# A change to a kernel

A Trainium2 kernel in raw Bass. Each change is traced through the code before it is run; then its result is given, and at the end why.

## The inputs

From the reference program:

~~~python
D_MODEL = 1024
BATCH = 1
SEQ = 256
DEPTH = 2
CHUNK = 64
N_MIXERS = 2
N_POOL_LAYERS = (DEPTH + 1) // 2
N_ATTN_LAYERS = DEPTH // 2
RMS_EPS = 1e-6
POOL_WINDOWS = (2, 4, 8, 16)
POOL_GROUPS = len(POOL_WINDOWS)
POOL_GW = D_MODEL // POOL_GROUPS
N_HEADS = 8
HEAD_DIM = 64
D_ATTN = N_HEADS * 2 * HEAD_DIM
Q_BLOCK = 128
ATTN_SCALE = HEAD_DIM ** -0.5
SUBLN_EPS = 1e-5
NEG_INF = -1e30
N_GROUPS = 4
EXPERTS_PER_GROUP = 8
N_EXPERTS = N_GROUPS * EXPERTS_PER_GROUP
TOP_K = 2
D_EXPERT = 512
DISPATCH_BLOCK = 256
kernel_name = "hybrid_pool_diffattn_hiermoe"
_drawn_inputs = setup_inputs
def setup_inputs(seed: int = 0) -> dict:
    key = jax.random.key(seed)
    ks = jax.random.split(key, 24)
    f32 = jnp.float32
    D = D_MODEL
    def nrm(k, shape, scale):
        return jax.random.normal(k, shape, f32) * scale
    return {
        "x": nrm(ks[0], (BATCH, SEQ, D), 1.0),
        "norm_mix_g": 1.0 + nrm(ks[1], (DEPTH, D), 0.02),
        "norm_ffn_g": 1.0 + nrm(ks[2], (DEPTH, D), 0.02),
        "pool_w": nrm(ks[3], (N_POOL_LAYERS, POOL_GROUPS, POOL_GW, POOL_GW), POOL_GW ** -0.5),
        "pool_scale": 1.0 + nrm(ks[4], (N_POOL_LAYERS, D), 0.02),
        "attn_wq": nrm(ks[5], (N_ATTN_LAYERS, D, D_ATTN), D ** -0.5),
        "attn_wk": nrm(ks[6], (N_ATTN_LAYERS, D, D_ATTN), D ** -0.5),
        "attn_wv": nrm(ks[7], (N_ATTN_LAYERS, D, D_ATTN), D ** -0.5),
        "attn_wo": nrm(ks[8], (N_ATTN_LAYERS, D_ATTN, D), D_ATTN ** -0.5),
        "attn_lq1": nrm(ks[9], (N_ATTN_LAYERS, HEAD_DIM), 0.1),
        "attn_lk1": nrm(ks[10], (N_ATTN_LAYERS, HEAD_DIM), 0.1),
        "attn_lq2": nrm(ks[11], (N_ATTN_LAYERS, HEAD_DIM), 0.1),
        "attn_lk2": nrm(ks[12], (N_ATTN_LAYERS, HEAD_DIM), 0.1),
        "attn_subln_g": 1.0 + nrm(ks[13], (N_ATTN_LAYERS, 2 * HEAD_DIM), 0.02),
        "moe_wg": nrm(ks[14], (DEPTH, D, N_GROUPS), D ** -0.5),
        "moe_bg": nrm(ks[15], (DEPTH, N_GROUPS), 0.01),
        "moe_we": nrm(ks[16], (DEPTH, D, N_EXPERTS), D ** -0.5),
        "moe_be": nrm(ks[17], (DEPTH, N_EXPERTS), 0.01),
        "moe_w1": nrm(ks[18], (DEPTH, N_EXPERTS, D, D_EXPERT), D ** -0.5),
        "moe_w3": nrm(ks[19], (DEPTH, N_EXPERTS, D, D_EXPERT), D ** -0.5),
        "moe_w2": nrm(ks[20], (DEPTH, N_EXPERTS, D_EXPERT, D), D_EXPERT ** -0.5),
        "final_g": 1.0 + nrm(ks[21], (D,), 0.02),
    }
def setup_inputs(seed=0):
    import zlib
    import numpy as np
    out = dict(_drawn_inputs(seed))
    spreads = {}
    factors = {'attn_lq1': 5.111,
     'attn_lk1': 8.0,
     'attn_subln_g': 10.373,
     'moe_bg': 9.282,
     'moe_be': 3.298,
     'final_g': 7.547,
     'attn_lq2': 8.0,
     'attn_lk2': 8.0}
    for name, (base, spread) in spreads.items():
        noise = np.random.default_rng([zlib.crc32(name.encode()), seed]).standard_normal(out[name].shape)
        drawn = base * np.exp(spread * noise) if base else spread * noise
        out[name] = __import__('jax').numpy.asarray(drawn.astype(out[name].dtype))
    for name, factor in factors.items():
        out[name] = (out[name] * factor).astype(out[name].dtype)
    return out
~~~

## The kernel

This version passes the check below. Parts that the changes do not touch are left out, as marked.

~~~python
import math
from contextlib import ExitStack
import numpy as np
import concourse.bass as bass
from concourse import mybir
F32 = mybir.dt.float32
I32 = mybir.dt.int32
ALU = mybir.AluOpType
ACT = mybir.ActivationFunctionType
AX = mybir.AxisListType.X
P = 128
S, D = 256, 1024
TH = S // P
KT = D // P
NH, HD = 8, 64
NG, EPG = 4, 8
NE = NG * EPG
F = 512
JT = F // P
SB = 32
NB = 2
CAP = SB * NB
PASSES = S // CAP
E4 = P // SB
# ... lines 25 to 29 left out
NGRP = NE // E4
# ... lines 31 to 35 left out
WINDOWS = (2, 4, 8, 16)
RMS_EPS, SUB_EPS = 1e-6, 1e-5
BIG = 1024.0
PEN = 1e30
LAM_INIT = 0.8 - 0.6 * math.exp(-0.3)
LW = P + S
# ... lines 42 to 53 stand in the diff
def shape_constants():
    c = np.zeros((P, C_ALL), np.float32)
    i = np.arange(P)
    c[:, C_ID:C_ID + P] = np.eye(P)
    c[:, C_U:C_U + P] = i[:, None] < i[None, :]
    c[:, C_ONE:C_ONE + P] = 1.0
    for half, at, keys in ((0, 0, P), (1, P, S)):
        q, k = i[:, None] + half * P, np.arange(keys)[None, :]
        c[:, C_DIST + at:C_DIST + at + keys] = np.where(k // 64 <= q // 64, np.abs(q - k), 1e33)
    c[:, C_IOTA:C_IOTA + CAP] = np.arange(CAP) + 1
    c[:, C_PLACE:C_PLACE + NE] = np.arange(NE) - BIG
    c[:, C_GROUP:C_GROUP + NE] = np.arange(NE) // EPG - BIG
    for g, win in enumerate(WINDOWS):
        t = np.arange(S)
# ... lines 68 to 75 stand in the diff
    with ExitStack() as ctx:
        def sb(name, shape, dt=F32):
            return ctx.enter_context(nc.sbuf_tensor(name, shape, dt))
        def sem(name):
            return ctx.enter_context(nc.semaphore(name))
        ring = sb("ring", [P, RING, CH])
        x_sb = sb("x_sb", [P, TH, D])
        h_sb = sb("h_sb", [P, TH, D])
        hT = sb("hT", [P, KT, S])
        late = sb("late", [P, 2048])
        spare = sb("spare", [P, CH])
        gain = late[:, 0:D]
        gcol = sb("gcol", [P, 3, KT])
        rrow = late[:, D:D + 2 * S].rearrange("p (a s) -> p a s", a=2)
        cst = sb("cst", [P, C_BAND])
        work = sb("work", [P, 6144])
        work2 = sb("work2", [P, 2304])
        wr = sb("wr", [P, 2, KT, NR])
        rb = sb("rb", [P, 2, NR])
# ... lines 95 to 97 left out
        W = sb("W", [P, TH, NE])
# ... lines 99 to 108 left out
        ssq, mean_x, root_x, newt_x = (small[:, c:c + 2] for c in (0, 2, 4, 6))
# ... lines 110 to 112 left out
        we_raw = work[:, 3584:4096].rearrange("p (l n) -> p l n", l=2)
        wg_raw = work2[:, 0:64].rearrange("p (l n) -> p l n", l=2)
        band = work[:, 0:len(WINDOWS) * BW]
# ... lines 116 to 130 left out
        onehot = work2[:, 0:1024].rearrange("p (u t b e s) -> p u t b e s", u=2, t=TH, b=NB, e=E4)
        gated = work2[:, 1024:1536].rearrange("p (t b e s) -> p t b e s", t=TH, b=NB, e=E4)
# ... lines 133 to 135 left out
        ps = ctx.enter_context(nc.psum_tensor("ps", [P, 8, 512], F32))
        acc = ps[:, 0:4, :].rearrange("p (t n) w -> p t n w", t=TH)
# ... lines 138 to 140 left out
        EARLY = (0, 1, 2, 3)
        LOGITS, RANKS = (5, 7), (6, 5)
# ... lines 143 to 149 left out
        s_c, s_band, s_pw, s_wraw, s_rb, s_lam = (sem(n) for n in ("s_c", "s_band", "s_pw", "s_wraw", "s_rb", "s_lam"))
# ... lines 151 to 153 left out
        gain_in, gcol_in = sem("gain_in"), sem("gcol_in")
# ... lines 155 to 158 left out
        s_wave, s_go, s_xa = sem("s_wave"), sem("s_go"), sem("s_xa")
# ... lines 160 to 165 left out
        s_x2 = sem("s_x2")
        s_h = sem("s_h")
        s_r = sem("s_r")
# ... lines 169 to 171 left out
        s_tr = sem("s_tr")
# ... lines 173 to 195 left out
        main = moe_sems("m")
# ... lines 197 to 217 left out
        def _(sp):
            def load(slot, src, signal):
# ... lines 220 to 222 left out
                sp.dma_start(dst, src).then_inc(signal, 16)
            def load_half(layer, c, half, signal):
                cols = slice(2048 * half, 2048 * half + 2048)
                sp.dma_start(ring[:, c % RING, cols], chunk_parts(layer, c // CPE, c % CPE)[:, cols]).then_inc(signal, 16)
            def row(dst, src):
                return sp.dma_start(dst, src.to_broadcast([P] + list(src.shape[1:])))
            for r, g in enumerate((norm_mix_g[0:1, :], pool_scale[0:1, :])):
                sp.dma_start(rows[32 * r:32 * r + 1, :], g).then_inc(s_rows, 16)
            for t in range(TH):
# ... lines 232 to 245 stand in the diff
            for layer in range(2):
                if layer == 1:
                    sp.dma_start(spare[:, :], chunk_parts(1, 1, CPE - 1)).then_inc(s_spare, 16)
                for slot in range(RING):
                    if layer == 1 and slot == RING - 2:
                        sp.wait_ge(s_o, NH)
                        sp.dma_start(aside[1], w2_aside[:, 2048:4096]).then_inc(s_aside, 16)
                        sp.wait_ge(s_os, NH)
                        sp.dma_start(late[:, :], chunk_parts(1, 2, CPE - 1)[:, 2048:4096]).then_inc(s_late, 16)
                    if layer == 1:
# ... lines 256 to 261 stand in the diff
                steady = CPE * BODY
                def stream(it, c):
                    e, j = divmod(c - RING, CPE)
                    sp.wait_ge(used[j], it * BODY + (layer * NE + e + 1))
                    load(c % RING, chunk_parts(layer, it * BODY + c // CPE, c % CPE), loaded[c % RING])
                for c in range(RING, steady):
                    if layer == 1 and c == LATE_C:
                        sp.wait_ge(s_half, 1)
                        load_half(1, c, 0, loaded[c % RING])
                        load_half(1, c + 1, 0, s_early)
                    elif layer == 1 and c == LATE_C + 1:
                        sp.wait_ge(used[1], NE + 1)
                        load_half(1, c, 1, loaded[c % RING])
                    elif c == LAST_C:
                        sp.wait_ge(used[(c - RING) % CPE], layer * NE + (c - RING) // CPE + 1)
                        load_half(layer, c, 0, s_first)
                        sp.wait_ge(used[(c + 1 - RING) % CPE], layer * NE + (c + 1 - RING) // CPE + 1)
# ... lines 279 to 281 left out
                        sp.wait_ge(used[(c + 2 - RING) % CPE], layer * NE + (c + 2 - RING) // CPE + 1)
# ... lines 283 to 286 left out
                if layer == 1:
                    row(gain[:, :], final_g.rearrange("(a d) -> a d", a=1)).then_inc(gain_in, 16)
                fb = more[layer]
                sp.wait_ge(s_route, layer + 1)
                most = sp.value_load(cnt[0:1, NE + NGRP:NE + NGRP + 1], min_val=0, max_val=S)
                with sp.If(most > CAP):
                    sp.wait_ge(main["y"], NE * (layer + 1))
                    with sp.Fori(0, PASSES - 1) as m:
                        with sp.If(most > CAP * m + CAP):
                            with sp.Fori(0, NE) as e:
# ... lines 297 to 299 left out
                                sp.wait_ge(fb["y"], n + 1)
                                sp.sem_inc(fb["passed"], 1)
                if layer == 0:
                    for c in range(ACH):
                        e, j = divmod(CPE * NE - RING + c, CPE)
                        sp.wait_ge(used[j], e + 1)
                        load(c, attn_parts(c), loaded[c])
                    for i, w in enumerate((lq1, lk1, lq2, lk2)):
                        row(lam4[:, i, :], w[0:1, :]).then_inc(s_lam, 16)
# ... lines 309 to 315 stand in the diff
        @block.gpsimd
        def _(pool):
            pool.wait_ge(s_wraw, 32)
            for layer in range(2):
                pool.tensor_copy(wr[:, layer, :, 0:NG], wg_raw[:, layer, :].rearrange("p (k n) -> p k n", k=KT)).then_inc(s_wr, 1)
                pool.tensor_copy(wr[:, layer, :, NG:NR], we_raw[:, layer, :].rearrange("p (k n) -> p k n", k=KT)).then_inc(s_wr, 1)
        @block.tensor
        def _(pe):
            def transposes(number, t):
                pe.wait_ge(s_x2, 2 * number + t + 1)
                if number == 1:
                    pe.wait_ge(s_xa, t + 1)
                for k in range(KT):
                    mm = pe.transpose(ps[:, 2 * t + k // 4, (k % 4) * P:(k % 4 + 1) * P],
                                      x_sb[:, t, :].rearrange("p (q k) -> p k q", k=KT)[:, k, :], ident)
                    if k % 4 == 3:
                        mm.then_inc(s_tr, 1)
            def keep_clock(products, bank):
                for _ in range(products):
                    pe.matmul(ps[:, bank, :], zero, cst[:, 0:512], start=True, stop=True)
            def broadcast(r, bank):
                p = slice(32 * r, 32 * r + 1)
                for i in range(2):
                    mm = pe.matmul(ps[:, bank + i, :], ones_row[p, :], rows[p, 512 * i:512 * (i + 1)], start=True, stop=True)
                mm.then_inc(s_bc, 1)
            def wait_hT(number, t):
                pe.wait_ge(s_hT[0], 2 * number + t + 1)
                pe.wait_ge(s_hT[1], min(2 * number + t + 1, 5))
            def logits_of(layer, number, t):
                wait_hT(number, t)
                for k in range(KT):
                    mm = pe.matmul(ps[:, LOGITS[t], 0:NR], hT[:, k, t * P:(t + 1) * P],
                                   wr[:, layer, k, :], start=(k == 0), stop=(k == KT - 1))
                mm.then_inc(s_lg, 1)
            def ranks(layer, t):
                pe.wait_ge(s_A, 2 * layer + t + 1)
                if t > 0:
                    pe.matmul(ps[:, RANKS[t], 0:NE], ones, A[:, 0, :], start=True, stop=False)
                pe.matmul(ps[:, RANKS[t], 0:NE], upper, A[:, t, :], start=(t == 0), stop=True).then_inc(s_rk, 1)
            def token_counts():
                pe.matmul(ps[:, RANKS[0], 0:NE], ones, A[:, 0, :], start=True, stop=False)
                pe.matmul(ps[:, RANKS[0], 0:NE], ones, A[:, 1, :], start=False, stop=True).then_inc(s_count, 1)
            def gather(signal, u, r, bank=4, cols=slice(0, NB * P)):
                for q in range(KPR):
                    kt = KPR * r + q
                    for t in range(TH):
                        mm = pe.matmul(xg_ps(bank)[:, q, cols], h_sb[:, t, kt * P:(kt + 1) * P],
                                       onehot[:, u, t].rearrange("p b e s -> p (b e s)")[:, cols],
                                       start=(t == 0), stop=(t == TH - 1))
                mm.then_inc(signal, 1)
# ... lines 366 to 369 left out
            def first_blocks(layer, t):
                pe.wait_ge(s_hn, 2 * layer + t + 1)
                if t == 0:
                    pe.wait_ge(s_place0, layer + 1)
                else:
                    pe.wait_ge(main["onehot"], layer * (NGRP + 1) + 1)
                for r in range(E4):
                    for q in range(KPR):
                        kt = KPR * r + q
                        mm = pe.matmul(xg_ps(EARLY[r])[:, q, 0:P], h_sb[:, t, kt * P:(kt + 1) * P],
                                       onehot[:, 0, t].rearrange("p b e s -> p (b e s)")[:, 0:P],
                                       start=(t == 0 and q == 0), stop=(t == TH - 1), skip_group_check=True)
                    if t == TH - 1:
                        mm.then_inc(main["xg"], 1)
# ... lines 384 to 547 left out
            def experts(layer):
                u0 = use_before(layer)
                other_blocks(layer)
                def one_group(gg, short):
# ... lines 552 to 554 left out
                    def tokens(k):
# ... lines 556 to 576 left out
            def passes(layer, most):
                fb = more[layer]
                with pe.Fori(0, PASSES - 1) as m:
                    with pe.If(most > CAP * m + CAP):
                        first_gather(fb, m * (NGRP + 1) + 1)
                        with pe.Fori(0, NGRP // 2) as pair:
                            for u in range(2):
# ... lines 584 to 587 left out
                                placed = m * (NGRP + 1) + pair * 2 + (u + 1)
                                group(fb, g, u, placed, placed * E4, lambda: None, lambda k: None, chunk, g + 1)
            pe.wait_ge(s_z, 1)
            pe.wait_ge(s_rows, 32)
            broadcast(0, 4)
            broadcast(1, 6)
            pe.wait_ge(s_h, 2)
            pe.wait_ge(s_band, 16)
# ... lines 596 to 603 stand in the diff
            for t in range(TH):
                if t == 1:
                    pe.wait_ge(s_bcc, 1)
                for g in range(4):
                    if t == 0:
                        pe.wait_ge(s_mixT[g % 2], g // 2 + 1)
                    for c in range(2):
                        mm = pe.matmul(ps[:, 4 + 2 * t + g // 2, (g % 2) * S:(g % 2 + 1) * S],
                                       mixT[:, 2 * g + c, t * P:(t + 1) * P], pw[:, g, c, :],
                                       start=(c == 0), stop=(c == 1))
                mm.then_inc(s_po, 1)
            pe.wait_ge(s_c, 16)
            pe.wait_ge(s_wr, 4)
            for t in range(TH):
# ... lines 618 to 628 stand in the diff
                u = CPE * NE // RING + 1
                def matrix(c, kt):
                    return ring[:, c + kt // 4, :].rearrange("p (k n) -> p k n", k=4)[:, kt % 4, :]
                for t in range(TH):
                    wait_hT(1, t)
                    for kt in range(KT):
                        if t == 0 and kt % 4 == 0:
                            pe.wait_ge(loaded[kt // 4], 16 * u)
                        if t == 0 and kt == KT - 2:
                            transposes(1, 1)
                        for i in range(2):
                            mm = pe.matmul(ps[:, 2 * t + i, :], hT[:, kt, t * P:(t + 1) * P],
                                           matrix(0, kt)[:, 512 * i:512 * (i + 1)], start=(kt == 0), stop=(kt == KT - 1))
                    mm.then_inc(s_vp, 1)
                pe.wait_ge(s_diag, 1)
                for t in range(TH):
                    mm = pe.matmul(ps[:, 4, t * P:(t + 1) * P], ones, diag[:, t, :], start=True, stop=True)
                mm.then_inc(s_rr, 1)
                def queries_keys(h):
# ... lines 648 to 651 left out
                    for i in range(2):
                        for kt in range(KT):
                            if h == 0 and kt % 4 == 0:
                                pe.wait_ge(loaded[2 + 2 * i + kt // 4], 16 * u)
                            mm = pe.matmul(ps[:, h % 2, i * S:(i + 1) * S], matrix(2 + 2 * i, kt)[:, h * P:(h + 1) * P],
                                           hT[:, kt, :], start=(kt == 0), stop=(kt == KT - 1))
                    mm.then_inc(s_q, 1)
                def scores(h):
# ... lines 660 to 665 left out
                    for queries, keys in ((slice(0, P), slice(0, P)), (slice(P, S), slice(0, S))):
                        for c in range(2):
                            r = slice(HD * c, HD * (c + 1))
                            cols = slice(queries.start, queries.start + keys.stop)
                            mm = pe.matmul(ps[:, 2 + c, cols], qT[r, h, queries], kT[r, h, keys], start=True, stop=True)
                    mm.then_inc(s_S, 1)
                def turn_weights(h):
# ... lines 673 to 678 left out
                    pe.transpose(bank[:, 2 * P:3 * P], qT[:, h, P:S], ident).then_inc(s_aT, 1)
# ... lines 680 to 688 left out
                def turn_output(h):
                    pe.wait_ge(s_os, h + 1)
                    for t in range(TH):
                        mm = pe.transpose(ps[:, 5 + h % 2, S + t * P:S + (t + 1) * P], h_sb[:, t, h * P:(h + 1) * P], ident)
                    mm.then_inc(s_oT, 1)
                def project(t, heads):
                    for h in heads:
# ... lines 696 to 698 left out
                        for i in range(2):
                            mm = pe.matmul(ps[:, 2 * t + i, :], qT[:, h, t * P:(t + 1) * P],
                                           matrix(6, h)[:, 512 * i:512 * (i + 1)], start=(h == 0), stop=(h == NH - 1))
                            if h == NH - 1:
                                mm.then_inc(s_wo, 1)
# ... lines 704 to 731 left out
                project(1, range(5, NH - 1))
                ranks(1, 0)
                project(1, range(NH - 1, NH))
                transposes(2, 1)
# ... lines 736 to 742 stand in the diff
                experts(1)
                most = pe.value_load(cnt[0:1, NE + NGRP:NE + NGRP + 1], min_val=0, max_val=S)
                with pe.If(most > CAP):
                    passes(1, most)
            most = pe.value_load(cnt[0:1, NE + NGRP:NE + NGRP + 1], min_val=0, max_val=S)
# ... lines 748 to 753 left out
        def _(act_e):
            chain = [0]
            def norm(count, t, squares=None):
                squares = h_sb[:, t, :] if squares is None else squares
                tokens = x_sb[:, t, :]
                if count == 0:
                    act_e.wait_ge(s_x[t], 16)
                elif count == 4:
                    act_e.wait_ge(s_go, 2)
                    tokens = acc[:, t, :, :].rearrange("p i n -> p (i n)")
                else:
                    act_e.wait_ge(s_x2, 2 * (count - 1) + t + 1)
                one = slice(t, t + 1)
                act_e.activation(squares, tokens, ACT.Square, accum_out=ssq[:, one]).then_inc(s_ssq, 1)
                act_e.wait_ge(s_ssq, 2 * count + t + 1)
                chain[0] += 1
                act_e.activation(root_x[:, one], ssq[:, one], ACT.Ln, scale=1.0 / D, bias=eps_x).then_inc(s_a, 1)
                act_e.wait_ge(s_a, chain[0])
                act_e.activation(root_x[:, one], root_x[:, one], ACT.Exp, scale=-0.5).then_inc(s_root, 1)
            def copy_hT(number, t):
                act_e.wait_ge(s_tr, 4 * number + 2 * t + 1)
                for k in range(4):
                    ins = act_e.mul(hT[:, k, t * P:(t + 1) * P], ps[:, 2 * t, k * P:(k + 1) * P], hT_gain(number)[:, k:k + 1])
                ins.then_inc(s_hT[1], 1)
            def with_gain(layer, u, r, bank, cols):
                for q in range(KPR):
                    kt = KPR * r + q
                    ins = act_e.mul(xg[:, u, kt].rearrange("p b e s -> p (b e s)")[:, cols], xg_ps(bank)[:, q, cols],
                                    gcol[:, 1 + layer, kt:kt + 1])
                return ins
            def gathered(s, layer, u, r, number, bank=4):
                act_e.wait_ge(s["xg"], number)
                with_gain(layer, u, r, bank, slice(0, NB * P)).then_inc(s["xgc"], 1)
# ... lines 787 to 789 left out
            def first_blocks_gathered(layer):
                for r in range(E4):
                    act_e.wait_ge(main["xg"], layer * (NGRP + 1) * E4 + r + 1)
                    with_gain(layer, 0, r, EARLY[r], slice(0, P)).then_inc(main["xgc"], 1)
                act_e.wait_ge(s_route, layer + 1)
                most = act_e.value_load(cnt[0:1, NE:NE + 1], min_val=0, max_val=S)
                with act_e.If(most > SB):
                    for r in range(E4):
                        act_e.wait_ge(s_xg1[layer], r + 1)
                        with_gain(layer, 0, r, FIRST[r], slice(P, 2 * P)).then_inc(s_xg1c[layer], 1)
            def group(s, layer, g, u, rounds, gates, gates_of, last=False):
                for k in range(E4):
                    n1 = g * E4 + (k + 1)
                    act_e.wait_ge(s["gu"], n1)
                    act_e.activation(sg[:, 0, :, :], gu_ps[:, :, gates(k), :], ACT.Exp, scale=-1.0).then_inc(s["exp"], 1)
                    gathered(s, layer, 1 - u, k, rounds + k + 1)
                    if last:
                        act_e.wait_ge(s_gt4, layer * E4 + k + 1)
                        act_e.copy(gateT[:, :, :], gt4_ps).then_inc(s_gtc4, 1)
                        continue
                    if k == 1:
                        act_e.wait_ge(s["gt"], gates_of)
                        act_e.copy(gateT[:, :, :], gt_ps).then_inc(s["gtc"], 1)
                    act_e.wait_ge(s["y"], n1)
                    for i in (2, 3):
                        ins = act_e.copy(y[SB * k:SB * (k + 1), :, 256 * i:256 * (i + 1)],
                                         y_ps[SB * i:SB * (i + 1), :, :])
                    ins.then_inc(s["yc_a"], 1)
            def experts(layer):
                first_blocks_gathered(layer)
                with act_e.Fori(0, ITERS) as it:
                    for gg in range(GPB):
                        group(main, layer, it * GPB + (layer * NGRP + gg), gg % 2,
                              it * (GPB * E4) + (layer * (NGRP + 1) + gg + 1) * E4,
                              lambda k, gg=gg: int(swapped(gg * E4 + k)), layer * (NGRP - 1) + gg + 1, gg == NGRP - 1)
                fb = more[layer]
                most = act_e.value_load(cnt[0:1, NE + NGRP:NE + NGRP + 1], min_val=0, max_val=S)
                with act_e.If(most > CAP):
                    with act_e.Fori(0, PASSES - 1) as m:
                        with act_e.If(most > CAP * m + CAP):
                            first_gathered(fb, layer, m * ((NGRP + 1) * E4))
                            with act_e.Fori(0, NGRP // 2) as pair:
                                for u in range(2):
                                    group(fb, layer, m * NGRP + pair * 2 + u, u, (m * (NGRP + 1) + pair * 2 + (u + 1)) * E4, lambda k: 0, m * NGRP + pair * 2 + (u + 1))
            def route(layer):
                act_e.wait_ge(s_dg, 2 * layer + 1)
# ... lines 836 to 841 stand in the diff
                norm(0, t)
# ... lines 843 to 848 stand in the diff
                act_e.copy(mixT[:, 2 * g:2 * g + 2, :], ps[:, g, :].rearrange("p (m s) -> p m s", m=2))\
                     .then_inc(s_mixT[1], 1)
            def normalise_tokens(layer, t):
                act_e.wait_ge(s_r, 4 * layer + t + 1)
                act_e.mul(h_sb[:, t, :].rearrange("p (k q) -> p k q", k=KT),
                          x_sb[:, t, :].rearrange("p (q k) -> p k q", k=KT), root_x[:, t:t + 1]).then_inc(s_hn, 1)
            act_e.wait_ge(gcol_in, 48)
            norm(1, 0, work[:, 0:D])
# ... lines 857 to 864 left out
            for t in range(TH):
                act_e.copy(x_sb[:, t, 512:1024], acc[:, t, 1, :]).then_inc(s_xa, 1)
            for t in range(TH):
                copy_hT(1, t)
                act_e.wait_ge(s_xa, t + 1)
                norm(2, t)
            for t in range(TH):
                act_e.wait_ge(s_vp, t + 1)
                act_e.wait_ge(s_r, 2 + t + 1)
                act_e.mul(v_sb[:, t, 0:512], ps[:, 2 * t, :], root_x[:, t:t + 1]).then_inc(s_vs[1], 1)
            act_e.wait_ge(s_ls, 1)
            act_e.activation(small[:, 434:436], small[:, 432:434], ACT.Exp).then_inc(s_le, 1)
            def copy_weights(h):
                act_e.wait_ge(s_aT, h + 1)
                act_e.copy(aT[:, h % 2, :], ps[:, 4 + 3 * (h % 2), 0:LW]).then_inc(s_aTc, 1)
# ... lines 880 to 892 left out
            def exponentials(h):
                act_e.wait_ge(s_m, 4 * (h + 1))
                for c in range(2):
                    for t, cols in ((0, slice(0, P)), (1, slice(P, LW))):
                        at = 440 + 8 * (h % 2) + 2 * c + t
                        act_e.activation(prob[:, h % 2, c, cols], prob[:, h % 2, c, cols], ACT.Exp,
                                         bias=small[:, at:at + 1], accum_out=small[:, at + 4:at + 5]).then_inc(s_ex, 1)
            def copy_output(h):
                act_e.wait_ge(s_oT, h + 1)
                act_e.copy(qT[:, h, :], ps[:, 5 + h % 2, S:2 * S]).then_inc(s_oTc, 1)
# ... lines 903 to 911 left out
            copy_hT(2, 0)
            for t in range(TH):
                norm(3, t, work[:, 4608:4608 + D])
                normalise_tokens(1, t)
# ... lines 916 to 922 stand in the diff
            def then(ins):
                chain[0] += 1
                ins.then_inc(s_v, 1)
                ve.wait_ge(s_v, chain[0])
            def newton(root, mean, factor):
                if root.shape[1] == 1:
                    then(ve.scalar_tensor_tensor(factor, root, mean, root, ALU.mult, ALU.mult))
                else:
                    then(ve.tensor_tensor(factor, root, root, ALU.mult))
                    then(ve.tensor_tensor(factor, factor, mean, ALU.mult))
                then(ve.scalar_tensor_tensor(root, factor, 1.5, root, ALU.add, ALU.mult))
            def root(count, t):
                one = slice(t, t + 1)
                ve.wait_ge(s_ssq, 2 * count + t + 1)
                then(ve.tensor_scalar(mean_x[:, one], ssq[:, one], -0.5 / D, -0.5 * RMS_EPS, ALU.mult, ALU.add))
                ve.wait_ge(s_root, 2 * count + t + 1)
                newton(root_x[:, one], mean_x[:, one], newt_x[:, one])
            def norm(count, t, g):
# ... lines 941 to 948 stand in the diff
                ins.then_inc(s_hT[0], 1)
            def token_factor(count, t):
                root(count, t)
                ve.sem_inc(s_r, 1)
            def sm(at, *shape):
                n = int(np.prod(shape))
                v = small[:, at:at + n]
# ... lines 956 to 962 left out
            def choose(layer, t):
# ... lines 964 to 970 left out
                if layer == 0 and t == 0:
                    ve.wait_ge(s_rb, 64)
# ... lines 973 to 975 left out
                ins = ve.tensor_scalar(dg, L[:, 0:NG], gtop, None, ALU.subtract)
                if t == TH - 1:
                    ins.then_inc(s_dg, 1)
# ... lines 979 to 984 left out
                ins = ve.tensor_tensor(d2, v2, v1, ALU.subtract)
                if t == TH - 1:
                    ins.then_inc(s_dg, 1)
                then(ve.tensor_scalar(one2, places, idx2, None, ALU.is_equal))
            def rank(layer, t):
                ve.wait_ge(s_rk, 2 * layer + t + 1)
                then(ve.scalar_tensor_tensor(R[:, t, 0:NE], ps[:, RANKS[t], 0:NE], 1.0, A[:, t, :], ALU.add, ALU.mult))
                place_block(t, 0, 0, 0).then_inc(main["onehot"] if t == TH - 1 else s_place0, 1)
            def count_tokens(layer):
                for t in range(TH):
                    ins = place_block(t, 0, 0, 1)
# ... lines 996 to 1003 left out
            def gates(layer):
# ... lines 1005 to 1021 left out
            def place(s, gl, u):
                for t in range(TH):
                    ins = ve.tensor_tensor(onehot[:, u, t, :, :, :],
# ... lines 1025 to 1027 left out
                ins.then_inc(s["onehot"], 1)
            def gate_rows(s, n1, blocks, m):
# ... lines 1030 to 1035 left out
                ve.tensor_tensor(sg[:, 3, b, :], sg[:, 2, b, :], gu_ps[:, b, m, :], ALU.mult).then_inc(s["gh"], 1)
                ve.wait_ge(s["gh"], n1)
                ve.tensor_tensor(act[:, b, :], sg[:, 3, b, :], gu_ps[:, b, 1 - m, :], ALU.mult).then_inc(s["act"], 1)
                ve.wait_ge(s["act"], n1)
                for i in range(blocks):
# ... lines 1041 to 1056 stand in the diff
                        for t in range(TH):
                            ins = ve.tensor_tensor(gated4[:, t, :, :, :],
                                                   onehot[:, u, t, :, k, :].unsqueeze(2).to_broadcast([P, NB, 4, SB]),
                                                   W[:, t, bass.ds(gl * E4 + k, 1)].unsqueeze(1).unsqueeze(3)
                                                   .to_broadcast([P, NB, 4, SB]), ALU.mult)
                        ins.then_inc(s_g4, 1)
                    count = tokens(k)
                    if count is None:
                        gate_rows(s, n1, NB, gates(k))
                    else:
                        with ve.If(count > SB):
# ... lines 1068 to 1073 stand in the diff
                        ve.tensor_copy(y4[:, 1, :], y_ps[:, 1, :]).then_inc(s["yc_a"], 1)
                        continue
                    for i in (0, 1):
                        ins = ve.tensor_copy(y[SB * k:SB * (k + 1), :, 256 * i:256 * (i + 1)],
                                             y_ps[SB * i:SB * (i + 1), :, :])
# ... lines 1079 to 1086 stand in the diff
                            return ve.value_load(cnt[0:1, bass.ds(it * BODY + (gg * E4 + k), 1)], min_val=0, max_val=S)
# ... lines 1088 to 1094 stand in the diff
                    with ve.Fori(0, PASSES - 1) as m:
                        with ve.If(most > CAP * m + CAP):
                            ve.tensor_scalar(R[:, :, 0:NE], R[:, :, 0:NE], -float(CAP), None, ALU.add).then_inc(fb["shift"], 1)
                            ve.wait_ge(fb["shift"], m + 1)
                            place(fb, 0, 0)
                            with ve.Fori(0, NGRP // 2) as pair:
                                for u in range(2):
                                    g = pair * 2 + u
                                    group(fb, m * NGRP + g, g, u, m * (NGRP + 1) + g + 1, lambda k: None, lambda k: 0)
                                    ve.wait_ge(fb["sc"], ACC * (m * NGRP + g + 1))
# ... lines 1105 to 1107 left out
            def residual(t, done, before):
                for i in range(2):
                    ve.wait_ge(done, before + 2 * t + i + 1)
                    xs = x_sb[:, t, 512 * i:512 * (i + 1)]
                    ins = ve.tensor_tensor(xs, xs, ps[:, 2 * t + i, :], ALU.add)
                ins.then_inc(s_x2, 1)
# ... lines 1114 to 1127 left out
            for t in range(TH):
# ... lines 1129 to 1131 left out
                ve.tensor_tensor(x_sb[:, t, :], x_sb[:, t, :], h_sb[:, t, :], ALU.add).then_inc(s_x2, 1)
            ve.wait_ge(gcol_in, 48)
            ve.wait_ge(s_c, 16)
# ... lines 1135 to 1145 left out
            for t in range(TH):
                ve.tensor_copy(x_sb[:, t, 0:512], acc[:, t, 0, :]).then_inc(s_x2, 1)
            for t in range(TH):
                copy_hT(1, t)
                token_factor(2, t)
                ins = ve.tensor_scalar(diag[:, t, :], ident, root_x[:, t:t + 1], None, ALU.mult)
            ins.then_inc(s_diag, 1)
            for t in range(TH):
                ve.wait_ge(s_vp, t + 1)
                ve.tensor_scalar(v_sb[:, t, 512:1024], ps[:, 2 * t + 1, :], root_x[:, t:t + 1], None, ALU.mult)\
                  .then_inc(s_vs[0], 1)
            ve.wait_ge(s_rr, 1)
# ... lines 1158 to 1163 stand in the diff
            ve.sem_inc(s_ls, 1)
            ve.wait_ge(s_le, 1)
            lam = small[:, 436:437]
            then(ve.tensor_tensor(lam, small[:, 434:435], small[:, 435:436], ALU.subtract))
            then(ve.tensor_scalar(lam, lam, LAM_INIT, None, ALU.add))
            then(ve.tensor_scalar(subg[:, :], subg[:, :], 1.0 - LAM_INIT, None, ALU.mult))
            def copy_queries_keys(h):
                ve.wait_ge(s_q, h + 1)
                ve.tensor_tensor(qk[:, :, h, :], ps[:, h % 2, :].rearrange("p (m s) -> p m s", m=2), rrow[:, :, :], ALU.mult)\
                  .then_inc(s_qc, 1)
            def logits(h):
                ve.wait_ge(s_S, h + 1)
                for c in range(2):
                    ve.scalar_tensor_tensor(prob[:, h % 2, c, :], dist, -(2.0 ** (-8.0 * (h + 1) / NH)),
                                            ps[:, 2 + c, 0:LW], ALU.mult, ALU.add).then_inc(s_L, 1)
                ve.wait_ge(s_L, 2 * (h + 1))
                for c in range(2):
                    for t, cols in ((0, slice(0, P)), (1, slice(P, LW))):
                        at = 440 + 8 * (h % 2) + 2 * c + t
                        ve.tensor_reduce(small[:, at:at + 1], prob[:, h % 2, c, cols], AX, ALU.max, negate=True)\
                          .then_inc(s_m, 1)
            def weights(h):
                ve.wait_ge(s_ex, 4 * (h + 1))
                at = 444 + 8 * (h % 2)
# ... lines 1188 to 1190 left out
                for t, cols in ((0, slice(0, P)), (1, slice(P, LW))):
                    ins = ve.tensor_scalar(prob[:, h % 2, 1, cols], prob[:, h % 2, 1, cols], r[:, 2 + t:3 + t], None, ALU.mult)
# ... lines 1193 to 1198 left out
            def normalise(h):
# ... lines 1200 to 1203 left out
                for t in range(TH):
                    ins = ve.scalar_tensor_tensor(h_sb[:, t, h * P:(h + 1) * P], ps[:, 5 + h % 2, t * P:(t + 1) * P],
                                                  small[:, 464 + t:465 + t], subg[:, :], ALU.mult, ALU.mult)
                ins.then_inc(s_os, 1)
# ... lines 1208 to 1216 left out
            for t in range(TH):
                residual(t, s_wo, 0)
                copy_hT(2, t, 1 - t)
                token_factor(3, t)
                choose(1, t)
                rank(1, t)
            count_tokens(1)
# ... lines 1224 to 1235 stand in the diff
def kernel(**inputs):
    import concourse.bacc as bacc
    from concourse.bass_utils import run_bass_kernel_spmd
    nc = bacc.Bacc("TRN2", target_bir_lowering=False, num_devices=1, dynamic_dma_scratch_size=1024)
    arrays, args = {}, []
    for name in _INS + ["consts"]:
        a = shape_constants() if name == "consts" else np.ascontiguousarray(inputs[name])
# ... lines 1243 to 1248 left out
~~~

## The check

Each version is built for the chip and then run in the instruction-level simulator with its race detector on. The run must end, and the outputs must be finite and agree with the reference within bounds. A version can fail by a data race, a semaphore race, a deadlock, NaN or inf, wrong values, a read of memory that it has not written, or a refusal by the build. The simulator fills memory that was never written with NaN and refuses most reads of bytes that still belong to an earlier tile.

## Change 1, to the kernel above

~~~diff
--- before.py
+++ after.py
@@ -42,12 +42,13 @@
 NR = NG + NE
 assert GPB % 2 == 0 and NGRP % 2 == 0
 assert (CPE * NE) % RING == 0 and ACH % RING == 0 and (CPE * BODY) % RING == 0
-C_ID, C_U, C_ONE, C_DIST = 0, P, 2 * P, 3 * P
-C_IOTA = C_DIST + LW
+C_ID, C_U, C_ONE, C_IOTA = 0, P, 2 * P, 3 * P
 C_PLACE = C_IOTA + CAP
 C_GROUP = C_PLACE + NE
-C_BAND = C_GROUP + NE
-BW = S + P
+C_DIST = C_GROUP + NE
+C_BAND = C_DIST + LW
+BH = P + max(WINDOWS)
+BW = BH + P
 C_ALL = C_BAND + len(WINDOWS) * BW
 FILL_LAST = 1
 FILL_NEXT = 3
@@ -68,8 +69,8 @@
         lag = t[None, :] - t[:, None]
         band = ((lag >= 0) & (lag < win)) / np.minimum(t + 1, win)[None, :] - (lag == 0)
         at = C_BAND + g * BW
-        c[:, at:at + S] = band[:P]
-        c[:, at + S:at + BW] = band[P:, P:]
+        c[:, at:at + BH] = band[:P, :BH]
+        c[:, at + BH:at + BW] = band[P:, P:]
     return c
 def build(nc, x, norm_mix_g, norm_ffn_g, pool_w, pool_scale, wq, wk, wv, wo, lq1, lk1, lq2, lk2, subln_g,
           moe_wg, moe_bg, moe_we, moe_be, moe_w1, moe_w3, moe_w2, final_g, consts, out):
@@ -232,14 +233,7 @@
                 sp.dma_start(x_sb[:, t, :], x[0, t * P:(t + 1) * P, :]).then_inc(s_x[t], 16)
             sp.dma_start(band, consts[:, C_BAND:C_ALL]).then_inc(s_band, 16)
             sp.dma_start(pw, pool_w[0].rearrange("g (c p) d -> p g c d", p=P)).then_inc(s_pw, 16)
-            sp.dma_start(cst[:, :], consts[:, 0:C_BAND]).then_inc(s_c, 16)
-            for i, g in enumerate((norm_mix_g[1, :], norm_ffn_g[0, :], norm_ffn_g[1, :])):
-                sp.dma_start(gcol[:, i, :], g.rearrange("(p k) -> p k", k=KT)).then_inc(gcol_in, 16)
-            sp.dma_start(wg_raw, moe_wg.rearrange("l (p k) n -> p l (k n)", k=KT)).then_inc(s_wraw, 16)
-            sp.dma_start(we_raw, moe_we.rearrange("l (p k) n -> p l (k n)", k=KT)).then_inc(s_wraw, 16)
-            for layer in range(2):
-                row(rb[:, layer, 0:NG], moe_bg[layer:layer + 1, :]).then_inc(s_rb, 16)
-                row(rb[:, layer, NG:NR], moe_be[layer:layer + 1, :]).then_inc(s_rb, 16)
+            sp.dma_start(cst[:, 0:C_DIST], consts[:, 0:C_DIST]).then_inc(s_c, 16)
             used = (main["gu"], main["gu"], main["y"])
             w2_aside = chunk_parts(1, 0, CPE - 1)
             attn_used = ((s_vp, 2), (s_vp, 2), (s_q, NH), (s_q, NH), (s_q, NH), (s_q, NH), (s_wo, 4), (s_wo, 4))
@@ -256,6 +250,8 @@
                         sp.wait_ge(*attn_used[slot])
                     c = slot + RING if layer == 1 and slot in (ASIDE_C, SPARE_C) else slot
                     load(slot, chunk_parts(layer, c // CPE, c % CPE), loaded[slot])
+                if layer == 0:
+                    sp.dma_start(cst[:, C_DIST:C_BAND], consts[:, C_DIST:C_BAND]).then_inc(s_c, 16)
                 if layer == 1:
                     sp.wait_ge(s_lg, 4)
                     sp.dma_start(aside[0], w2_aside[:, 0:2048]).then_inc(s_aside, 16)
@@ -309,7 +305,10 @@
                     row(subg[:, :], subln_g[0:1, :]).then_inc(s_lam, 16)
             for t in range(TH):
                 for i in range(2):
-                    sp.wait_ge(s_h, 2 + 2 * t + i + 1)
+                    if (t, i) == (TH - 1, 1):
+                        sp.wait_ge(s_xa, TH + 1)
+                    else:
+                        sp.wait_ge(s_h, 2 + 2 * t + i + 1)
                     cols = slice(512 * i, 512 * (i + 1))
                     sp.dma_start(out[0, t * P:(t + 1) * P, cols], h_sb[:, t, cols]).then_inc(s_out, 16)
             sp.wait_ge(s_out, 64)
@@ -596,8 +595,10 @@
             for m in range(KT):
                 at = (m // 2) * BW
                 o = ps[:, m // 2, (m % 2) * S:(m % 2 + 1) * S]
-                pe.matmul(o, h_sb[:, 0, m * P:(m + 1) * P], band[:, at:at + S], start=True, stop=False)
-                mm = pe.matmul(o[:, P:S], h_sb[:, 1, m * P:(m + 1) * P], band[:, at + S:at + BW], start=False, stop=True)
+                pe.matmul(o[:, 0:BH], h_sb[:, 0, m * P:(m + 1) * P], band[:, at:at + BH], start=(m % 2 == 0), stop=False,
+                          skip_group_check=True)
+                mm = pe.matmul(o[:, P:S], h_sb[:, 1, m * P:(m + 1) * P], band[:, at + BH:at + BW], start=False, stop=True,
+                               skip_group_check=True)
                 if m % 2 == 1:
                     mm.then_inc(s_mix, 1)
             pe.wait_ge(s_pw, 16)
@@ -618,11 +619,14 @@
                 transposes(0, t)
             for t in range(TH):
                 logits_of(0, 0, t)
-            for t in range(TH):
-                ranks(0, t)
-                if t == TH - 1:
-                    token_counts()
-                first_blocks(0, t)
+            keep_clock(1, 4)
+            ranks(0, 0)
+            keep_clock(1, 4)
+            first_blocks(0, 0)
+            keep_clock(1, 4)
+            ranks(0, 1)
+            token_counts()
+            first_blocks(0, 1)
             experts(0)
             def second_layer():
                 transposes(1, 0)
@@ -736,7 +740,7 @@
                 keep_clock(1, 4)
                 logits_of(1, 2, 1)
                 first_blocks(1, 0)
-                keep_clock(1, 4)
+                keep_clock(2, 4)
                 ranks(1, 1)
                 token_counts()
                 first_blocks(1, 1)
@@ -836,6 +840,10 @@
                 act_e.activation(small[:, 400:408], small[:, 408:416], ACT.Exp).then_inc(s_eg, 1)
                 act_e.wait_ge(s_dg, 2 * layer + 2)
                 act_e.activation(small[:, 416:418], small[:, 418:420], ACT.Exp).then_inc(s_eg, 1)
+            for i, g in enumerate((norm_mix_g[1, :], norm_ffn_g[0, :], norm_ffn_g[1, :])):
+                act_e.dma_start(gcol[:, i, :], g.rearrange("(p k) -> p k", k=KT)).then_inc(gcol_in, 16)
+            act_e.dma_start(wg_raw, moe_wg.rearrange("l (p k) n -> p l (k n)", k=KT)).then_inc(s_wraw, 16)
+            act_e.dma_start(we_raw, moe_we.rearrange("l (p k) n -> p l (k n)", k=KT)).then_inc(s_wraw, 16)
             act_e.preload_act_table_set("natural_log_exp_and_others")
             act_e.wait_ge(s_z, 1)
             for t in range(TH):
@@ -843,6 +851,10 @@
             def copy_gain(number, dst, bank):
                 act_e.wait_ge(s_bc, number)
                 act_e.copy(dst, ps[:, bank:bank + 2, :].rearrange("p a b -> p (a b)")).then_inc(s_bcc, 1)
+            for layer in range(2):
+                for cols, bias in ((slice(0, NG), moe_bg), (slice(NG, NR), moe_be)):
+                    act_e.dma_start(rb[:, layer, cols], bias[layer:layer + 1, :].to_broadcast([P, cols.stop - cols.start]))\
+                         .then_inc(s_rb, 16)
             copy_gain(2, gain[:, :], 6)
             for g in (1, 3):
                 act_e.wait_ge(s_mix, g + 1)
@@ -916,7 +928,9 @@
             route(1)
             experts(1)
             for t in range(TH):
-                norm(4, t)
+                norm(4, t, work[:, 4608:4608 + D])
+            act_e.wait_ge(s_r, 7)
+            act_e.mul(h_sb[:, 1, 512:D], h_sb[:, 1, 512:D], root_x[:, 1:2]).then_inc(s_xa, 1)
         @block.vector
         def _(ve):
             chain = [0]
@@ -941,8 +955,8 @@
                 root(count, t)
                 ve.scalar_tensor_tensor(h_sb[:, t, :], x_sb[:, t, :], root_x[:, t:t + 1], g, ALU.mult, ALU.mult).then_inc(s_h, 1)
             def copy_hT(number, t, first=1):
-                ve.wait_ge(s_tr, 4 * number + 2 * t + 2)
                 for i in range(first, 2):
+                    ve.wait_ge(s_tr, 4 * number + 2 * t + i + 1)
                     ins = ve.tensor_tensor(hT[:, 4 * i:4 * i + 4, t * P:(t + 1) * P],
                                            ps[:, 2 * t + i, :].rearrange("p (k s) -> p k s", k=4),
                                            hT_gain(number)[:, 4 * i:4 * i + 4].unsqueeze(2).to_broadcast([P, 4, P]), ALU.mult)
@@ -1041,16 +1055,10 @@
                     ins = ve.transpose(actT[:, i, :].rearrange("p (q s) -> p q s", q=JT),
                                        act[:, i, :].rearrange("p (i q) -> p q i", q=JT))
                 ins.then_inc(s["actT"], 1)
-            def group(s, g, gl, u, placed, tokens, gates, last=None):
+            def group(s, g, gl, u, placed, tokens, gates, last=None, clear=None):
                 ve.wait_ge(s["xg"], placed * E4)
                 place(s, gl + 1, 1 - u)
                 ve.wait_ge(s["onehot"], placed)
-                for t in range(0 if last is not None else TH):
-                    ins = ve.tensor_tensor(gated[:, t, :, :, :], onehot[:, u, t, :, :, :],
-                                           W[:, t, bass.ds(gl * E4, E4)].unsqueeze(1).unsqueeze(3).to_broadcast([P, NB, E4, SB]),
-                                           ALU.mult)
-                if last is None:
-                    ins.then_inc(s["gated"], 1)
                 for k in range(E4):
                     n1 = g * E4 + (k + 1)
                     if last is not None:
@@ -1068,6 +1076,15 @@
                             gate_rows(s, n1, NB, gates(k))
                         with ve.Else():
                             gate_rows(s, n1, 1, gates(k))
+                    if k == 0 and last is None:
+                        for t in range(TH):
+                            ins = ve.tensor_tensor(gated[:, t, :, :, :], onehot[:, u, t, :, :, :],
+                                                   W[:, t, bass.ds(gl * E4, E4)].unsqueeze(1).unsqueeze(3)
+                                                   .to_broadcast([P, NB, E4, SB]), ALU.mult)
+                        ins.then_inc(s["gated"], 1)
+                    if k == 1 and clear is not None:
+                        ve.wait_ge(s["xgc"], clear)
+                        then(ve.memset(ps[:, 0:4, :], 0.0))
                     ve.wait_ge(s["y"], n1)
                     if last is not None:
                         ve.tensor_copy(y4[:, 0, :], y_ps[:, 0, :]).then_inc(s["yc_v"], 1)
@@ -1079,8 +1096,6 @@
                     ins.then_inc(s["yc_v"], 1)
             def experts(layer):
                 gates(layer)
-                ve.wait_ge(main["xgc"], (layer * (NGRP + 1) + 1) * E4)
-                then(ve.memset(ps[:, 0:4, :], 0.0))
                 with ve.Fori(0, ITERS) as it:
                     for gg in range(GPB):
                         def tokens(k, gg=gg):
@@ -1088,7 +1103,7 @@
                         group(main, it * GPB + (layer * NGRP + gg), it * GPB + gg, gg % 2,
                               it * GPB + (layer * (NGRP + 1) + gg + 1), tokens,
                               lambda k, gg=gg: int(swapped(gg * E4 + k)),
-                              layer if gg == NGRP - 1 else None)
+                              layer if gg == NGRP - 1 else None, (layer * (NGRP + 1) + 1) * E4 if gg == 0 else None)
                 fb = more[layer]
                 most = ve.value_load(cnt[0:1, NE + NGRP:NE + NGRP + 1], min_val=0, max_val=S)
                 with ve.If(most > CAP):
@@ -1158,6 +1173,7 @@
             then(ve.tensor_scalar(rrow[:, 0, :], ps[:, 4, 0:S], HD ** -0.5, None, ALU.mult))
             then(ve.tensor_copy(rrow[:, 1, :], ps[:, 4, 0:S]))
             ve.wait_ge(s_lam, 80)
+            ve.wait_ge(s_c, 32)
             for i in range(2):
                 then(ve.tensor_tensor(small[:, 700:764], lam4[:, 2 * i, :], lam4[:, 2 * i + 1, :], ALU.mult))
                 then(ve.tensor_reduce(small[:, 432 + i:433 + i], small[:, 700:764], AX, ALU.add))
@@ -1224,12 +1240,15 @@
             experts(1)
             ve.wait_ge(gain_in, 16)
             sums_done(1)
-            for t in range(TH):
-                root(4, t)
-                for i in range(2):
-                    cols = slice(512 * i, 512 * (i + 1))
-                    ve.scalar_tensor_tensor(h_sb[:, t, cols], acc[:, t, i, :], root_x[:, t:t + 1], gain[:, cols],
-                                            ALU.mult, ALU.mult).then_inc(s_h, 1)
+            halves = [slice(512 * i, 512 * (i + 1)) for i in range(2)]
+            for i, cols in enumerate(halves):
+                then(ve.tensor_tensor(h_sb[:, 1, cols], acc[:, 1, i, :], gain[:, cols], ALU.mult))
+            root(4, 0)
+            for i, cols in enumerate(halves):
+                ve.scalar_tensor_tensor(h_sb[:, 0, cols], acc[:, 0, i, :], root_x[:, 0:1], gain[:, cols],
+                                        ALU.mult, ALU.mult).then_inc(s_h, 1)
+            token_factor(4, 1)
+            ve.tensor_scalar(h_sb[:, 1, halves[0]], h_sb[:, 1, halves[0]], root_x[:, 1:2], None, ALU.mult).then_inc(s_h, 1)
 _INS = ["x", "norm_mix_g", "norm_ffn_g", "pool_w", "pool_scale", "attn_wq", "attn_wk", "attn_wv", "attn_wo",
         "attn_lq1", "attn_lk1", "attn_lq2", "attn_lk2", "attn_subln_g", "moe_wg", "moe_bg", "moe_we", "moe_be",
         "moe_w1", "moe_w3", "moe_w2", "final_g"]
~~~

### Trace

1. The diff in order:
   - The constant columns are reordered, and each band shrinks to `BH = P + max(WINDOWS)`, `BW = BH + P`.
   - The band fill follows the new widths.
   - sp loads `cst[:, 0:C_DIST]` on `s_c`. The `gcol`, `wg_raw`, `we_raw` and `rb` loads leave sp.
   - After the layer 0 ring loads, sp loads `cst[:, C_DIST:C_BAND]`, also on `s_c`.
   - The last output store waits `s_xa` at `TH + 1`.
   - The mixer matmuls in banks 0 to 3 change widths and start flags.
   - `keep_clock` products on bank 4 are added in both layers.
   - The Activation queue takes the moved loads.
   - `norm(4, t)` squares into `work`, and a final `mul` writes half of `h_sb`.
   - `copy_hT` on vector waits per bank.
   - `gated` and the clearing of banks 0 to 3 move inside `group`.
   - Vector adds `wait_ge(s_c, 32)`, and the final normalisation is reordered.

2. Layout. `C_IOTA` = 384, `C_PLACE` = 448, `C_GROUP` = 480, `C_DIST` = 512 and `C_BAND` = 512 + 384 = 896. `keep_clock` reads `cst[:, 0:512]`, exactly the first load. `BH` = 144 and `BW` = 272. Source row 127 with window 16 reaches column 142, below 144. The band occupies 1088 columns of `work`, clear of `we_raw` at 3584. The numbers agree.

3. Mixer accumulation. For m = 0 the start matmul clears the bits of bank 0 on all four quadrants and writes columns 0:144. The second matmul adds on 128:144 and overwrites 144:256, where the bits are clear. For m = 1 the first matmul has no start and writes 256:400 over clear bits; the second adds on 384:400 and overwrites 400:512. m = 6 and 7 repeat this in bank 3. The PSUM page of the Trainium skill states this bit rule, so the sums are right.

4. Loads on the Activation queue. `gcol_in` is waited at 48 (three loads), `s_wraw` at 32 (two), `s_rb` at 64 (four). Each wait needs every increment on its semaphore. Gpsimd copies the raw weights only after 32. Full totals close these.

5. The constants on `s_c`. The first load is `sp.dma_start(cst[:, 0:C_DIST], ...).then_inc(s_c, 16)`. sp then enters `for slot in range(RING)` with layer 0. The printed waits there sit under `layer == 1`, so only `load(...)` calls follow. Next comes `sp.dma_start(cst[:, C_DIST:C_BAND], ...).then_inc(s_c, 16)`. Does anything hold the second load until the first has landed, or until the readers have passed 16? No printed line does; `load` has omitted lines, on which nothing is assumed.

6. The waits on it. Tensor has `pe.wait_ge(s_c, 16)`, and vector has `ve.wait_ge(s_c, 16)` after the pool residual. With both loads in flight the semaphore goes from 0 to 32. The value 16 can be 16 increments of the first load, or 10 of the first and 6 of the second, or all of the second. The DMA page of the Trainium skill says completion is not FIFO per issuing engine and warns of two DMAs in flight that share one semaphore. So 16 does not prove that `ident`, `upper`, `ones` and the iota columns landed. Only the later wait of 32 is a full total. Before the change one load fed `s_c` and 16 was its total. Does the printed code share a semaphore this way elsewhere? `s_x[t]` is one per load, `s_first` and `s_early` are separate, and `s_rows` is waited at 32. This suspicion stays open as a fault.

7. `keep_clock` in layer 0. It follows `pe.wait_ge(s_c, 16)` and writes bank 4. The pool output in bank 4 was consumed before `s_x2`, which `transposes(0, t)` waited for. Logits use banks 5 and 7, ranks 6 and 5, and early blocks 0 to 3, so bank 4 is free there.

8. `group`. `clear` is passed for gg = 0. `last` is reached only at gg = NGRP - 1 and its semaphores serve one trip, which points to one trip of `ITERS`; hence one clear. It waits `xgc` at `(layer*(NGRP+1)+1)*E4`, which covers the four early blocks. The clear completes before `yc_v` of k = 1, which group 0's scatter should need. Where tensor waits for `gated` and scatters is left out, so neither order can be followed further.

9. `copy_hT`. For i = 0 the wait is `4*number + 2*t + 1`, the first half's increment, and bank 2t is read. For i = 1 it is one higher. Each matches its bank.

10. Final section. `s_r` has 6 increments through count 3, and `token_factor(4, 1)` makes 7, which activation awaits. Vector's products with `gain` in `h_sb[:, 1]` completed through `then` before that. The store waits `s_xa` at 3, reached by two earlier increments plus the new one. `s_h` reaches 3, 4, 5 for the other stores.

11. PSUM in the final section. Vector now reads `acc[:, 1, i, :]`, banks 2 and 3, before `root(4, 0)`. Activation reads banks 0 and 1 in `norm(4, 0)`, then banks 2 and 3 in `norm(4, 1)`, waiting only for `s_go` and its own semaphores. Is vector finished by then? Two reads of 512 take about 1.3 us; activation's 1024-wide Square, Ln and Exp take longer, roughly 1.4 us. No semaphore orders the pair. The PSUM page counts read against read on one bank as a collision, so this is a second, timing-dependent weakness.

12. Weighing. The shared `s_c` is met near the start and is unordered by construction on every schedule; the wait of 16 can be met by either load. The bank 2 and 3 overlap comes only at the end and depends on timing. Layout, accumulation and the other counts hold. The forecast is a semaphore race on `s_c`, with some chance that same-queue loads are taken as ordered and the version passes.

Verdict before the run: it fails with a semaphore race (chance of passing: 36 in 100).

### Result

The version failed with a semaphore race.

~~~text
SemaphoreRace: PE (I-640) waits for semaphore $111 s_c >= 16, which can be met by SP (I-58) (incremented it to 16) and also by SP (I-67) (incremented it to 32): on hardware the wait may pass after either.
~~~

## Trying a fix

Steps 5 and 6 found it: the message's PE wait is `pe.wait_ge(s_c, 16)`, and SP I-67, reaching 32, is likely the added distance load. That load can leave `s_c`; `s_lam`, which vector awaits in full one line earlier, can count it as a sixth load.

~~~diff
--- before.py
+++ after.py
@@ -252,5 +252,5 @@
                     load(slot, chunk_parts(layer, c // CPE, c % CPE), loaded[slot])
                 if layer == 0:
-                    sp.dma_start(cst[:, C_DIST:C_BAND], consts[:, C_DIST:C_BAND]).then_inc(s_c, 16)
+                    sp.dma_start(cst[:, C_DIST:C_BAND], consts[:, C_DIST:C_BAND]).then_inc(s_lam, 16)
                 if layer == 1:
                     sp.wait_ge(s_lg, 4)
@@ -1173,6 +1173,5 @@
             then(ve.tensor_scalar(rrow[:, 0, :], ps[:, 4, 0:S], HD ** -0.5, None, ALU.mult))
             then(ve.tensor_copy(rrow[:, 1, :], ps[:, 4, 0:S]))
-            ve.wait_ge(s_lam, 80)
-            ve.wait_ge(s_c, 32)
+            ve.wait_ge(s_lam, 96)
             for i in range(2):
                 then(ve.tensor_tensor(small[:, 700:764], lam4[:, 2 * i, :], lam4[:, 2 * i + 1, :], ALU.mult))
~~~

`s_c` keeps one load, so 16 is its full total. `s_lam` takes four `lam4` rows, `subg` and the distance columns: 6 times 16 is 96, and the one printed wait asks for all of it before `logits` reads `dist`. A wait on `s_lam` in a left-out line would break this, which is unlikely. A fault hidden behind the first, in the final section or the moved clearing, is the larger risk. Chance of passing: 80 in 100.

The patched version failed with a data race.

~~~text
PsumBankConflict: PSUM bank conflict (core 0): Activation READ(ps) and the earlier DVE READ(ps) both use PSUM bank 2, partitions 0-31, and nothing orders them: the earlier instruction is DVE instruction #854 and engine Activation is only synchronized with DVE instructions through #852. Two engines may not access one 2048-byte PSUM bank within the same 32-partition quadrant at the same time, reads included and whether or not their bytes overlap (here partitions 0-127 on DVE and 0-127 on Activation): the bank is one single-ported RAM per partition and the hardware does not arbitrate. On trn2 the NEFF runs to completion and NRT reports TRAINIUM_NC_ERROR_TYPE_PSUM_COLLISION (NRT_EXEC_COMPLETED_WITH_ERR, code 1004), a colliding read can return corrupted data and a colliding Activation or DVE write is mostly dropped; measured for every pairing of a PE write, an Activation read or write and a DVE read or write in one block, clean across quadrants and across banks. Order the two with a semaphore wait, or put them on different banks. (neuron-cc's scheduler fences such pairs, in a pass concour
~~~

### A second try, on top of the first

The first fault is gone: the race on `s_c` no longer shows, and the second weakness of step 11 does. The message names bank 2 on core 0, an Activation read against the earlier DVE read #854, with Activation synchronized only through #852. Bank 2 is `acc[:, 1, 0, :]`. Vector reads it in the added early product with `gain`, before `root(4, 0)`; activation reads it in the Square of `norm(4, 1)`, having waited for `s_go` at 2 and its own semaphores. The change's reordering set this off; bank 3 has the same slip. Activation needs a signal after both products. `then` has already waited for their completion, so a `sem_inc` on `s_r` suffices: its six earlier increments make this the seventh, and `token_factor(4, 1)` the eighth.

~~~diff
--- before.py
+++ after.py
@@ -929,6 +929,8 @@
             experts(1)
             for t in range(TH):
+                if t == 1:
+                    act_e.wait_ge(s_r, 7)
                 norm(4, t, work[:, 4608:4608 + D])
-            act_e.wait_ge(s_r, 7)
+            act_e.wait_ge(s_r, 8)
             act_e.mul(h_sb[:, 1, 512:D], h_sb[:, 1, 512:D], root_x[:, 1:2]).then_inc(s_xa, 1)
         @block.vector
@@ -1243,4 +1245,5 @@
             for i, cols in enumerate(halves):
                 then(ve.tensor_tensor(h_sb[:, 1, cols], acc[:, 1, i, :], gain[:, cols], ALU.mult))
+            ve.sem_inc(s_r, 1)
             root(4, 0)
             for i, cols in enumerate(halves):
~~~

Activation now starts on banks 2 and 3 only after both products are complete. Banks 0 and 1 were already ordered, because `root(4, 0)` waits for `s_ssq` from the first Square. The seventh increment precedes vector's wait in `root(4, 0)`, so no cycle arises, and the final `mul` at 8 still follows `token_factor(4, 1)`. The remaining risk is a wrong earlier count of `s_r` or a fault in the last stores. Chance of passing: 88 in 100.

The patched version passed the check.

The passing run confirms that both faults are gone under the check; it was not run on a chip. The patch cures them: `s_c` again has one load, and activation waits for vector's reads of banks 2 and 3. It gives up any overlap of those products with the second Square. Each part had its run: the first patch removed the semaphore race, and the second patch was the only difference in the passing run.

## Why change 1 failed

The DMA page of the Trainium skill decides the first: with two DMAs in flight that share one semaphore, the later one's early engine completions can fill the count before the first has fully landed. A chip could read stale `ident`, `upper` or `ones` if an engine lagged behind the ring loads; this was not run. The PSUM page decides the second: reads by two engines in one bank and quadrant collide. Before the change, `root(4, t)` made vector's reads follow that Square.

The trace in hindsight. The forecast was right. Steps 5 and 6 decided the first failure. Step 6 is false in "or all of the second": both loads span 128 partitions and so 16 engines, and each engine's increment lands only after its earlier writes, so each second-load increment follows that engine's first. Its "10 of the first and 6 of the second" holds.

Step 11 found the second failure, which the first hid. Its "No semaphore orders the pair" was enough for the check; its durations are an estimate. Timing decides whether the two reads meet on a chip, but not what the check reports, so step 12 was wrong to let it weigh in the forecast.

Step 1 overstates the final `mul`: it writes the second half of `h_sb[:, 1]`, a quarter of `h_sb`.

Steps 7, 8 and 10 rest partly on left-out lines. The patched version keeps the `keep_clock` calls and the moved clearing and passes, which supports these steps without proving each reason in them.

To carry over. When a change puts another load on a semaphore, check that each wait counts it, or that its increments are ordered after the wait or after the increments which the wait counts; issue order on one queue is no such order. When it moves a read of PSUM ahead of a wait, check what that wait ordered, reads included.
